# A change to a kernel

A Trainium2 kernel in Tile. Each change is traced through the code before it is run; then its result is given, and at the end why.

## The inputs

From the reference program:

~~~python
D_MODEL = 1024
BATCH = 1
SEQ = 2048
DEPTH = 2
DEC_BATCH = 8
DEC_SEQ = 1
PAST_LEN = 16384
PAGE_SIZE = 128
N_META = 16
W_BRANCH = 512
D_MIX = 3 * W_BRANCH
CONV_W = 4
RG_BLOCKS = 8
RG_BLOCK = W_BRANCH // RG_BLOCKS
RG_C = 8.0
RET_HEADS = 4
RET_DK = W_BRANCH // RET_HEADS
RET_CHUNK = 64
ROPE_BASE = 10000.0
GDN_HEADS = 4
GDN_DK = W_BRANCH // GDN_HEADS
GDN_CHUNK = 64
EPS = 1e-6
DEEPNORM_ALPHA = (2.0 * DEPTH) ** 0.25
DEEPNORM_BETA = (8.0 * DEPTH) ** -0.25
D_IN = 10 * W_BRANCH + 2 * GDN_HEADS
kernel_name = "hymba_rglru_retention_gdn_deepnorm_step"
_drawn_inputs = setup_inputs
def setup_inputs(seed: int = 0) -> dict:
    key = jax.random.key(seed)
    ks = jax.random.split(key, 32)
    nrm = jax.random.normal
    f32 = jnp.float32
    a_init = jax.random.uniform(ks[12], (DEPTH, W_BRANCH), f32, 0.9, 0.999)
    dt = jnp.exp(jax.random.uniform(ks[16], (DEPTH, GDN_HEADS), f32, math.log(1e-3), math.log(1e-1)))
    return {
        "x_prompt": nrm(ks[0], (BATCH, SEQ, D_MODEL), f32),
        "x_sample": nrm(ks[1], (DEC_BATCH, DEC_SEQ, D_MODEL), f32),
        "state_rglru_h": 0.5 * nrm(ks[2], (DEPTH, DEC_BATCH, W_BRANCH), f32),
        "state_rglru_conv": nrm(ks[3], (DEPTH, DEC_BATCH, CONV_W - 1, W_BRANCH), f32),
        "state_ret": 0.5 * nrm(ks[4], (DEPTH, DEC_BATCH, RET_HEADS, RET_DK, RET_DK), f32),
        "state_gdn_conv": nrm(ks[5], (DEPTH, DEC_BATCH, CONV_W - 1, 3 * W_BRANCH), f32),
        "state_gdn": 0.1 * nrm(ks[6], (DEPTH, DEC_BATCH, GDN_HEADS, GDN_DK, GDN_DK), f32),
        "meta_tokens": nrm(ks[7], (N_META, D_MODEL), f32),
        "w_in": nrm(ks[8], (DEPTH, D_MODEL, D_IN), f32) * D_MODEL ** -0.5,
        "rg_conv_w": nrm(ks[9], (DEPTH, CONV_W, W_BRANCH), f32) * CONV_W ** -0.5,
        "rg_conv_b": 0.01 * nrm(ks[10], (DEPTH, W_BRANCH), f32),
        "rg_w_a": nrm(ks[11], (DEPTH, RG_BLOCKS, RG_BLOCK, RG_BLOCK), f32) * RG_BLOCK ** -0.5,
        "rg_b_a": 0.01 * nrm(ks[13], (DEPTH, W_BRANCH), f32),
        "rg_w_x": nrm(ks[14], (DEPTH, RG_BLOCKS, RG_BLOCK, RG_BLOCK), f32) * RG_BLOCK ** -0.5,
        "rg_b_x": 0.01 * nrm(ks[15], (DEPTH, W_BRANCH), f32),
        "rg_lambda": jnp.log(a_init) - jnp.log1p(-a_init),
        "ret_gn_w": 1.0 + 0.02 * nrm(ks[17], (DEPTH, W_BRANCH), f32),
        "ret_gn_b": 0.01 * nrm(ks[18], (DEPTH, W_BRANCH), f32),
        "gdn_conv_w": nrm(ks[19], (DEPTH, CONV_W, 3 * W_BRANCH), f32) * CONV_W ** -0.5,
        "gdn_a_log": jnp.log(jax.random.uniform(ks[20], (DEPTH, GDN_HEADS), f32, 1.0, 16.0)),
        "gdn_dt_bias": dt + jnp.log(-jnp.expm1(-dt)),
        "gdn_norm_w": 1.0 + 0.02 * nrm(ks[21], (DEPTH, GDN_DK), f32),
        "w_out": nrm(ks[22], (DEPTH, D_MIX, D_MODEL), f32) * (D_MIX ** -0.5) * DEEPNORM_BETA,
        "ln_w": 1.0 + 0.02 * nrm(ks[23], (DEPTH, D_MODEL), f32),
        "ln_b": 0.01 * nrm(ks[24], (DEPTH, D_MODEL), f32),
    }
def setup_inputs(seed=0):
    import zlib
    import numpy as np
    out = dict(_drawn_inputs(seed))
    spreads = {}
    factors = {'meta_tokens': 2.703,
     'rg_b_a': 21.722,
     'rg_b_x': 8.0,
     'ret_gn_w': 21.335,
     'ret_gn_b': 42.05,
     'gdn_norm_w': 32.931}
    for name, (base, spread) in spreads.items():
        noise = np.random.default_rng([zlib.crc32(name.encode()), seed]).standard_normal(out[name].shape)
        drawn = base * np.exp(spread * noise) if base else spread * noise
        out[name] = __import__('jax').numpy.asarray(drawn.astype(out[name].dtype))
    for name, factor in factors.items():
        out[name] = (out[name] * factor).astype(out[name].dtype)
    return out
~~~

## The kernel

This version passes the check below. Parts that the changes do not touch are left out, as marked.

~~~python
from contextlib import ExitStack
import concourse.bass as bass
import concourse.tile as tile
from concourse import mybir
from concourse._compat import with_exitstack
F32 = mybir.dt.float32
F32R = mybir.dt.float32r
BF = mybir.dt.bfloat16
AF = mybir.ActivationFunctionType
OP = mybir.AluOpType
AX = mybir.AxisListType.X
PSUM = bass.MemoryType.PSUM
DEPTH = 2
NP = 2064
NS = 8
T = NP + NS
NM = 16
D = 1024
EPS = 1e-6
ALPHA = (2.0 * DEPTH) ** 0.25
GAM = [1.0 - 2.0 ** (-5.0 - h) for h in range(4)]
SCK = 128.0 ** -0.5
HALF = 1024
STAGES = ("K0 K1 K2 K3 A0 B0 A1 C0 C1 B1 A2 C2 C3 B2 A3 B3".split(), "K0 K1 K2 K3 A0 B0 A1 C0 B1 C1 B2 C2 B3 C3 A2 A3".split())
NEG = -32768.0
_C = {}
_off = 0
for _n, _w in (("ident", 128), ("m1", 128), ("minc", 128), ("ind", 2), ("ones", 1), ("ones128", 1),
               ("maskc", 64), ("negm", 64), ("dret", 512), ("kdec", 4), ("kdect", 4), ("epsr", 4),
               ("valid", 9), ("swap", 128), ("id64", 64), ("sel", 8), ("sel32", 32)):
    _C[_n] = (_off, _off + _w)
    _off += _w
NCONST = _off
_V = {}
_off = 0
for _n, _w in (("rgcw", 16), ("rgcb", 4), ("ba", 4), ("bx", 4), ("lam", 4), ("gnw", 4), ("gnb", 4),
               ("gcw", 48), ("nw", 1)):
    _V[_n] = (_off, _off + _w)
    _off += _w
NVEC = _off
class Pump:
    def __init__(self):
        self.q, self.left, self.wait, self.credit = [], 0, 0, 0.0
        self.aux, self.aux_rate, self.aux_credit = [], 0.0, 0.0
    def begin(self, n, delay=10):
        self.left, self.wait, self.credit = n - delay, delay, 0.0
    def add(self, gen, n):
        self.q.append([gen, n])
    def add_aux(self, gen, rate):
        self.aux.append([gen, 1])
        self.aux_rate = rate
    @staticmethod
    def _step(q):
        try:
            next(q[0][0])
            q[0][1] = max(1, q[0][1] - 1)
        except StopIteration:
            q.pop(0)
    def tick(self):
        if self.wait:
            self.wait -= 1
        elif self.q:
            self.credit += sum(n for _, n in self.q) / max(1, self.left)
            while self.credit >= 1 and self.q:
                self.credit -= 1
                self._step(self.q)
        self.left -= 1
        if self.aux:
            self.aux_credit += self.aux_rate
            while self.aux_credit >= 1 and self.aux:
                self.aux_credit -= 1
                self._step(self.aux)
    def drain(self):
        while self.q:
            self._step(self.q)
    def drain_aux(self):
        while self.aux:
            self._step(self.aux)
class Blk:
    def __init__(self, i, c0, n):
        self.i, self.c0, self.n = i, c0, n
BLKS = ([Blk(0, 0, 512), Blk(1, 512, 512)], [Blk(0, 0, 384), Blk(1, 384, 384), Blk(2, 768, 280)])
@with_exitstack
def hymba_step(ctx: ExitStack, tc: tile.TileContext, x0t, x0, win, wab, wout, wg, vec, fbc, const, rope,
               rgh0, convb, sret, sgdn,
               o_y, o_hp, o_hs, o_cp, o_cs, o_rp, o_rs, o_gp, o_gs):
    nc = tc.nc
    V, A, PE, G, SP = nc.vector, nc.scalar, nc.tensor, nc.gpsimd, nc.sync
    cst = ctx.enter_context(tc.tile_pool(name="cst", bufs=1))
    lay = ctx.enter_context(tc.tile_pool(name="lay", bufs=1))
    wk = ctx.enter_context(tc.tile_pool(name="wk", bufs=1))
    sm = ctx.enter_context(tc.tile_pool(name="sm", bufs=1))
    psum = ctx.enter_context(tc.tile_pool(name="psum", bufs=1, space=PSUM))
    mix_c = [0, HALF, NP, T]
    mix_d = [tc.dram_tile([12, 128, mix_c[i + 1] - mix_c[i]], F32, name=f"mix_d{i}") for i in range(3)]
    x1_d = [tc.dram_tile([min(128, T - c), D], F32, name=f"x1_d{c}") for c in range(0, T, 128)]
    kt_d = tc.dram_tile([4, 128, HALF + 24], F32, name="kt_d")
    dt_d = tc.dram_tile([4, 128, 9 * 64], F32, name="dt_d")
    row_d = tc.dram_tile([2 * DEPTH * 4, NS * 128], F32, name="row_d")
    ct = cst.tile([128, NCONST], F32, name="ct")
    def C(name):
        a, b = _C[name]
        return ct[:, a:b]
    ident = C("ident")
    ones_l = C("ones").to_broadcast([128, 128])
    mean_l = C("ones128").to_broadcast([128, 128])
    identb = cst.tile([128, 128], BF, name="identb")
    negb = cst.tile([128, 64], BF, name="negb")
    m1r = cst.tile([128, 128], F32R, name="m1r")
    dret = C("dret").rearrange("p (h i) -> p h i", h=4)
    NW = 2
    W0 = NW * 2048
    X0 = W0 + 128
    arena = cst.tile([128, X0 + 16 * 1048], F32R, name="arena")
    ttbd = cst.tile([128, 4, 128], F32, name="ttbd")
    G.memset(ttbd, 0.0)
    attb = [cst.tile([128, 4, 128], F32, name=f"attb{i}") for i in range(2)]
    for a in attb:
        G.memset(a, 0.0)
    st_g = [cst.tile([128, 128], F32, name=f"stg{h}") for h in range(4)]
    st_r = [cst.tile([128, 128], F32, name=f"str{h}") for h in range(4)]
    carry = cst.tile([128, 16, 3], F32, name="carry")
    hcar = cst.tile([128, 4], F32, name="hcar")
    def pt(name="pt"):
        return psum.tile([128, 512], F32, tag="pt", name=name, bufs=2)
    def pj():
        return psum.tile([128, 512], F32, tag="pj", name="pj", bufs=2)
    def pz2():
        return psum.tile([128, 1024], F32, tag="pz", name="pz", bufs=1)
    def p1(tag):
        return psum.tile([128, 512], F32, tag=tag, name=tag, bufs=1)
    def big(tag, name=None, n=1052, dt=F32, bufs=2):
        return wk.tile([128, n], dt, tag=tag, name=name or tag, bufs=bufs)
    def small(name, shape, bufs=1):
        return sm.tile(shape, F32, tag=name, name=name, bufs=bufs)
    def softplus(out, x, P, n, pre):
        work = wk.tile([128, 4, 64], F32, tag="gm", name=pre, bufs=2)
        e, s, q, r = (work[:P, i, :n] for i in range(4))
        V.scalar_tensor_tensor(out=e, in0=x, scalar=-1.0, in1=x, op0=OP.mult, op1=OP.max)
        A.activation(e, e, AF.Exp, scale=-1.0)
        V.tensor_scalar(r, e, 2.0, None, op0=OP.add)
        V.reciprocal(r, r)
        V.tensor_tensor(s, e, r, op=OP.mult)
        V.tensor_tensor(q, s, s, op=OP.mult)
# ... lines 145 to 147 left out
        V.scalar_tensor_tensor(out=r, in0=r, scalar=1.0, in1=s, op0=OP.add, op1=OP.mult)
        V.tensor_scalar(e, x, 0.0, None, op0=OP.max)
        V.scalar_tensor_tensor(out=out, in0=r, scalar=2.0, in1=e, op0=OP.mult, op1=OP.add)
    pump = Pump()
    SLABS = dict(K=(28,), A=(0, 4), B=(8, 12, 16, 20), C=(24, 32, 36))
    order = [(l, j + int(st[1])) for l in range(DEPTH) for sb in range(2) for st in STAGES[sb]
             for j in SLABS[st[0]]]
    nsl = len(order) // DEPTH
    cur = dict(fetched=0, split=0, used=0, raw=None, ahead=False)
    def fetch():
        l, j = order[cur["fetched"]]
        cur["raw"] = big("raw", n=1024, bufs=1)
        SP.dma_start(cur["raw"], win[l, j].rearrange("p k e -> p (k e)"))
        cur["fetched"] += 1
    def split(sub=G):
        s = cur["split"] % NW
        w = arena[:, s * 2048:(s + 1) * 2048].rearrange("p (a c) -> p a c", a=2)
        A.copy(w[:, 0], cur["raw"])
        sub.tensor_tensor(w[:, 1], cur["raw"], w[:, 0].bitcast(F32), op=OP.subtract)
        cur["split"] += 1
        if cur["fetched"] % nsl:
            fetch()
    hook = dict(pre=None, post=None, last=None)
    def slab():
        s = cur["used"] % NW
        cur["used"] += 1
        cur["ahead"] = cur["split"] == cur["used"] and cur["used"] % nsl
        if cur["used"] % (nsl // 2) == 0:
            hook["last"]()
        return arena[:, s * 2048:(s + 1) * 2048].rearrange("p (a k e) -> p a k e", a=2, k=8)
    def xview(b):
        return arena[:, X0 + 16 * b.c0:X0 + 16 * (b.c0 + b.n)].rearrange(
            "p (a k c) -> p a k c", a=2, k=8)
    def proj(w, b, m=128):
# ... lines 182 to 185 left out
        for k in range(8):
            for e, (a, c) in enumerate(((0, 0), (0, 1), (1, 0))):
                PE.matmul(ps[:m, :b.n], w[:, a, k], xv[:, c, k], start=(k + e == 0), stop=(k + e == 9))
                pump.tick()
        if cur["ahead"]:
            cur["ahead"] = False
            split()
        if hook["post"]:
            hook["post"](b.i)
        return ps
    class XLoad:
        def __init__(self, l, sb):
            self.l, self.t0, self.staged, self.done, self.tile = l, sb * HALF, 0, 0, {}
            self.pieces = []
            for b in BLKS[sb]:
                if l == 0:
                    self.pieces += [(b, 4 * e) for e in range(2)]
                else:
                    self.pieces += [(b, d0) for d0 in range(0, b.n, 256)]
        def stage(self):
            i = self.staged
            if i == len(self.pieces):
                return
            self.staged += 1
            b, e = self.pieces[i]
            st = wk.tile([128, 2048], F32, tag=("ap", "tab")[i % 2], name="xraw", bufs=1)
            self.tile[i] = st
            t = self.t0 + b.c0
            if self.l == 0:
                st = st.rearrange("p (k c) -> p k c", k=4)
                for k in (0, 2):
                    SP.dma_start(st[:, k:k + 2, :b.n], x0t[:, e + k:e + k + 2, t:t + b.n])
            else:
                for j in range(2):
                    n = min(128, b.n - e - 128 * j)
                    if n > 0:
                        SP.dma_start(st[:n, 1024 * j:1024 * j + 1024], x1_d[(t + e) // 128 + j])
        def block(self, i):
            while self.done < len(self.pieces) and self.pieces[self.done][0].i == i:
                b, e = self.pieces[self.done]
                while self.staged <= self.done:
                    self.stage()
                st = self.tile.pop(self.done)
                xv = xview(b)
                if self.l == 0:
# ... lines 231 to 238 left out
                else:
                    for j in range(2):
                        n = min(128, b.n - e - 128 * j)
                        d0 = e + 128 * j
                        for q in range(2 if n > 0 else 0):
# ... lines 244 to 251 left out
                            if (j, q) != (1, 1):
                                yield
                self.done += 1
                self.stage()
                yield
    nxt = {}
    def layer(l):
        vt = lay.tile([128, NVEC], F32, name="vt", tag="vt")
        SP.dma_start(vt, vec[l])
        def VV(name):
            a, b = _V[name]
            return vt[:, a:b]
        fb = lay.tile([128, 8], F32, name="fb", tag="fb")
        SP.dma_start(fb, fbc[l:l + 1, 0:8].to_broadcast([128, 8]))
        cb = lay.tile([128, 16, 3, NS], F32, name="cb", tag="cb")
        SP.dma_start(cb, convb[l])
        cs = lay.tile([128, 16, NS], F32, name="cs", tag="cs")
        G.dma_start(o_cs[l, :, :, 0:2, :], convb[l, :, :, 1:3, :])
        h0 = lay.tile([128, 4, NS], F32, name="h0", tag="h0")
        SP.dma_start(h0, rgh0[l])
        hba = lay.tile([128, 8], F32, name="hba", tag="hba")
        V.tensor_scalar(hba, vt[:, _V["ba"][0]:_V["bx"][1]], 0.5, None, op0=OP.mult)
        gcw = lay.tile([128, 48], F32, name="gcw", tag="gcw")
        V.tensor_scalar(gcw, VV("gcw"), 0.5, None, op0=OP.mult)
        sp4 = lay.tile([128, 2, 4], F32, name="sp4", tag="sp4")
# ... lines 277 to 280 left out
        nea = lay.tile([128, 4], F32, name="nea", tag="nea")
        A.activation(nea, fb[:, 0:4], AF.Exp)
        V.tensor_scalar(nea, nea, -1.0, None, op0=OP.mult)
        rab = wk.tile([128, 128], F32, tag="junk", name="rab", bufs=1)[:, :64].rearrange("p (k e) -> p k e", k=8)
        wabt = arena[:, W0:W0 + 128].rearrange("p (k e) -> p k e", k=8)
        SP.dma_start(rab, wab[l])
        A.copy(wabt[:, :, 0:8], rab)
        V.tensor_tensor(wabt[:, :, 8:16], rab, wabt[:, :, 0:8].bitcast(F32), op=OP.subtract)
# ... lines 289 to 293 left out
        def sblock(sb):
# ... lines 295 to 297 left out
            NT = 8 if sb == 0 else 9
# ... lines 299 to 304 left out
            def x_ahead(i):
                pump.drain_aux()
                for _ in xl.block(i):
                    pass
                if i + 1 < len(blks):
                    pump.add_aux(xl.block(i + 1), 5 / 24)
            def conv(j, w, taps, bias, c, mid=None):
                ur = big("ur")
                A.copy(ur[:, 0:3], carry[:, j])
                for b in blks:
                    ps = proj(w, b)
                    A.copy(ur[:, 3 + b.c0:3 + b.c0 + b.n], ps[:, :b.n])
                    if bias is None:
                        A.activation(c[:, b.c0:b.c0 + b.n], ps[:, :b.n], AF.Copy, scale=taps[3])
                    else:
                        A.activation(c[:, b.c0:b.c0 + b.n], ps[:, :b.n], AF.Identity, scale=taps[3], bias=bias)
                    if mid and b.i == 0:
                        mid()
                for q in range(3):
# ... lines 324 to 329 left out
                if samp:
                    A.copy(cs[:, j], ur[:, 3 + s0:3 + ts])
                return c
            def gate(w, mid=None):
                g = big("g")
                for b in blks:
                    ps = proj(w, b)
                    gs = g[:, b.c0:b.c0 + b.n]
                    A.activation(gs, ps[:, :b.n], AF.Tanh, scale=0.5)
                    V.scalar_tensor_tensor(out=gs, in0=gs, scalar=1.0, in1=ps[:, :b.n],
                                           op0=OP.add, op1=OP.mult)
                    if mid and b.i == 0:
                        mid()
                return g
            def silu_of(c):
                t = big("cc", "th", bufs=1)
                A.activation(t[:, :ts], c[:, :ts], AF.Tanh)
                V.scalar_tensor_tensor(out=c[:, :ts], in0=t[:, :ts], scalar=1.0, in1=c[:, :ts],
                                       op0=OP.add, op1=OP.mult)
            def put_mix(r, y, n):
                G.dma_start(mix_d[sb][r], y[:, :np_])
                if n > np_:
                    G.dma_start(mix_d[2][r], y[:, np_:n])
# ... lines 353 to 358 left out
            ggp = sm.tile([128, 2, 9, 4], F32R, tag="ggp", name="ggp", bufs=1)
# ... lines 360 to 373 left out
            def gates_proj(bs):
                if not gab_:
                    gab_.append(big("ur", "gab"))
                for b in bs:
                    ps = pj()
                    xv = xview(b)
                    for k in range(8):
                        for c in range(2):
                            PE.matmul(ps[:16, :b.n], wabt[:, k], xv[:, c, k], start=(k + c == 0), stop=(k + c == 8))
                    A.copy(gab_[0][:16, b.c0:b.c0 + b.n], ps[:16, :b.n])
# ... lines 384 to 434 left out
            def keys(h):
                kT = big("kT")
                conv(8 + h, slab(), [gcw[:, 12 * q + 4 + h:12 * q + 5 + h] for q in range(4)], None, kT,
                     mid=None if h else lambda: gates_proj(blks[:1]))
                pump_next(keys_bg(h, kT), 4 + 2 * len(tl))
            def keys_bg(h, kT):
                dt = wk.tile([128, 9, 64], F32, tag="dt", name="dt", bufs=1)
                for t4, nt, R in tl:
                    m = min(64, R)
                    gm, gl = (wk.tile([128, 4, 64], F32R, tag="gm", name="gm", bufs=2) for _ in range(2))
# ... lines 445 to 459 left out
                for t4, nt, R in tl:
# ... lines 461 to 471 left out
                    gm = wk.tile([128, 4, 64], F32, tag="gm", name="gm", bufs=2)
# ... lines 473 to 479 left out
            def scales():
                V.tensor_scalar(nb2[:, :NT], ssk[:, :NT], EPS, None, op0=OP.add)
                V.reciprocal(nb2[:, :NT], nb2[:, :NT])
                A.activation(rk[:, :NT], nb2[:, :NT], AF.Sqrt)
                V.tensor_tensor(brk[:, :NT], bt[:, :NT], rk[:, :NT], op=OP.mult)
                V.scalar_tensor_tensor(out=nb2[:, :NT], in0=bt[:, :NT], scalar=-1.0, in1=nb2[:, :NT],
                                       op0=OP.mult, op1=OP.mult)
                V.tensor_tensor(kcs[:, :NT], nb2[:, :NT], egc[:, :NT], op=OP.mult)
            def solve(a_, nbs, t_, prod, P, n):
                G.memset(t_[:P], 0.0)
                V.memset(t_.rearrange("p i j -> p (i j)")[:P, 0:32 * n:33], 1.0)
                for i in range(1, n):
                    pr = prod[:P, :i * i].rearrange("p (c j) -> p c j", c=i)
                    V.scalar_tensor_tensor(out=pr, in0=a_[:P, i:i + 1, 0:i].to_broadcast([P, i, i]),
                                           scalar=nbs[:P, i:i + 1],
                                           in1=t_[:P, 0:i, 0:i].rearrange("p j c -> p c j"),
                                           op0=OP.mult, op1=OP.mult)
                    V.tensor_reduce(out=t_[:P, i, 0:i], in_=pr, axis=AX, op=OP.add)
                    for _ in range(1 + (i >= 16) + (i >= 24)):
                        yield
            def inverses():
# ... lines 501 to 506 left out
                a_ = wk.tile([128, 32, 32], F32, tag="q", name="as_", bufs=2)
# ... lines 508 to 518 left out
                for q in range(2):
                    s = slice(16 * q, 16 * q + 16)
                    pg = pt("pg").rearrange("p (s c) -> p s c", c=32)
                    gt = wk.tile([128, 16, 32], F32, tag="gm2", name="gt", bufs=1)
# ... lines 523 to 541 left out
                if samp:
# ... lines 543 to 548 left out
                    t_ = wk.tile([128, 16, 32], F32, tag="gm2", name="gt", bufs=1)
                    G.memset(t_[:32], 0.0)
                    prod = wk.tile([128, 256], F32, tag="gm", name="prod", bufs=2)
# ... lines 552 to 567 left out
            def chainlink(*gens):
                for x in gens:
                    for _ in x:
                        yield
            def weave(a, b, n):
                k = 0
                for _ in a:
                    yield
                    k += 1
                    if k % n == 0 and next(b, 0) is None:
                        yield
                for _ in b:
                    yield
            def delta_bg(h, qT, kT, vT, g):
                dt = wk.tile([128, 9, 64], F32, tag="dt", name="dt", bufs=1)
# ... lines 583 to 592 left out
                S = st_g[h]
                class Group:
                    pass
                def alloc(i):
# ... lines 597 to 602 left out
                    elif i == 1:
                        kv2 = wk.tile([128, 2, 2, 4, 128], F32, tag="ap", name="kv2", bufs=1)
                        q.kk, q.uv = kv2[:, 0], kv2[:, 1]
                    else:
                        tk = wk.tile([128, 2, 2, 1, 128], F32, tag="tk", name="tk", bufs=1)
# ... lines 608 to 614 left out
                def prep(q):
# ... lines 616 to 623 left out
                    def inv_t(i):
                        return ttbd[:R, i, :R] if R == 128 else tth
# ... lines 626 to 669 left out
                    for i in range(nt):
                        jk = wk.tile([128, 128], F32, tag="junk", name="jk", bufs=1)
# ... lines 672 to 706 left out
                def outs(q):
                    nt, R = q.nt, q.R
                    po = p1("po").rearrange("p (t c) -> p t c", t=4)
                    for i in range(nt):
                        PE.matmul(po[:R, i], q.at[:R, i] if R == 128 else q.at, q.uv[:R, 1, i], start=True, stop=True,
                                  skip_group_check=True)
                    V.tensor_tensor(q.o[:R, :nt], q.o[:R, :nt], po[:R, :nt], op=OP.add)
                    for i in range(nt):
                        jk = wk.tile([128, 128], F32, tag="junk", name="jk", bufs=1)
                        A.activation(jk[:R], q.o[:R, i], AF.Square, accum_out=sso[:R, q.t4 + i:q.t4 + i + 1])
                    yield
                def norm(q):
                    nt, R, c0 = q.nt, q.R, q.c0
                    V.tensor_tensor(q.o[:R, :nt], q.o[:R, :nt],
                                    sso[:R, q.t4:q.t5].unsqueeze(2).to_broadcast([R, nt, 128]), op=OP.mult)
                    yield
                    pn = pt("pno").rearrange("p (t c) -> p t c", t=4)
                    for i in range(nt):
                        PE.transpose(pn[:, i, :R], q.o[:R, i], C("swap") if R == 128 else ident[:R, :R])
                    gv = g[:, c0:c0 + nt * R].rearrange("p (t c) -> p t c", t=nt)
                    V.scalar_tensor_tensor(out=gv, in0=pn[:, :nt, :R], scalar=VV("nw"), in1=gv,
                                           op0=OP.mult, op1=OP.mult)
                    yield
# ... lines 730 to 753 left out
            def outer(sv, vcol, kcol, row, dec, dst):
# ... lines 755 to 757 left out
                vr = wk.tile([128, 128], F32, tag="junk", name="vr", bufs=1)[:NS]
# ... lines 759 to 770 left out
            def fl(x):
                return x.rearrange("p h b -> p (h b)")
            def samples_delta(swork):
# ... lines 774 to 786 left out
                for h in range(4):
                    sv = wk.tile([128, 2, NS, 128], F32, tag="ap", name="sv", bufs=1)
# ... lines 789 to 820 left out
            def samples_ret(swork):
# ... lines 822 to 829 left out
                for h in range(4):
                    sv = wk.tile([128, 2, NS, 128], F32, tag="tab", name="sv", bufs=1)
# ... lines 832 to 857 left out
            def rot(w, out):
                tb = tabs[0]
                sw = big("ur", "sw")
                for b in blks:
                    bs = slice(b.c0, b.c0 + b.n)
                    ps = proj(w, b)
                    A.copy(sw[0:64, bs], ps[64:128, :b.n])
                    A.copy(sw[64:128, bs], ps[0:64, :b.n])
                    V.tensor_tensor(out[:, bs], ps[:, :b.n], tb[:, 0, bs], op=OP.mult)
                V.tensor_tensor(sw[:, :ts], sw[:, :ts], tb[:, 1, :ts], op=OP.mult)
                V.tensor_tensor(out[:, :ts], out[:, :ts], sw[:, :ts], op=OP.add)
            def retention(h):
                if h == 0:
                    tabs[0] = wk.tile([128, 2, 1048], F32, tag="tab", name="tabs", bufs=1)
# ... lines 872 to 886 left out
            def retention_bg(h, qT, kT, vT, g):
                S = st_r[h]
# ... lines 889 to 896 left out
                def alloc(gi):
# ... lines 898 to 904 left out
                    else:
                        tk = wk.tile([128, 2, 2, 1, 128], F32, tag="tk", name="tk", bufs=1)
# ... lines 907 to 978 left out
            def rglru(i):
# ... lines 980 to 982 left out
                wgt = lay.tile([128, 2, 128], F32, name="wgt", tag="wgt", bufs=1)
# ... lines 984 to 992 left out
            def rglru_gates(i, c, wgt, rx):
                r, x_ = big("a1", "r", bufs=1), big("a2", "ix", bufs=1)
                ch, cl = big("a3", "ch", dt=F32R, bufs=1), big("a4", "cl", dt=F32R, bufs=1)
                wv = wk.tile([128, 2, 2, 128], F32R, tag="tk", name="wv", bufs=1)
# ... lines 997 to 1018 left out
            def rglru_scan(i, rx, g):
# ... lines 1020 to 1022 left out
                A.activation(s[:, :ts], r[:, :ts], AF.Tanh, scale=sp4[:, 1, i:i + 1], bias=sp4[:, 1, i:i + 1])
                A.activation(r[:, :ts], r[:, :ts], AF.Exp, scale=sp4[:, 0, i:i + 1], bias=sp4[:, 0, i:i + 1])
                G.tensor_tensor(y[:, :ts], r[:, :ts], r[:, :ts], op=OP.mult)
                yield
                V.scalar_tensor_tensor(out=s[:, :ts], in0=y[:, :ts], scalar=1.0, in1=s[:, :ts],
                                       op0=OP.add, op1=OP.mult)
                yield
                A.activation(s[:, :ts], s[:, :ts], AF.Sqrt, scale=0.25)
                V.tensor_tensor(x_[:, :ts], x_[:, :ts], s[:, :ts], op=OP.mult)
                V.tensor_tensor_scan(out=s[:, :np_], data0=r[:, :np_], data1=x_[:, :np_],
# ... lines 1033 to 1041 left out
                yield
            after = []
            def pump_next(gen, n):
                after.append((gen, n))
            stages = dict(A=rglru, B=retention, C=delta, K=keys)
            nmm = 24 * len(blks)
            def tail_x(i):
                if i == 0:
                    pump.add_aux(nxt["x"].block(0), 4 / 24)
            def last_slab():
                if sb == 0:
                    nxt["x"] = XLoad(l, 1)
                    nxt["x"].stage()
                    nxt["x"].stage()
                    hook["post"] = tail_x
                else:
                    nxt["o"] = o_load(0)
                    hook["post"] = wo_free
            hook["last"] = last_slab
            n_inv = sum(len(SLABS[st[0]]) for st in STAGES[sb][4:STAGES[sb].index("C0")])
            for i_st, st in enumerate(STAGES[sb]):
                if st == STAGES[1][-1] and samp:
                    wo_load(l)
                if st == "K0":
# ... lines 1066 to 1070 left out
                if st == "C0":
                    pump.drain_aux()
                pump.begin(nmm * len(SLABS[st[0]]))
                stages[st[0]](int(st[1]))
                hook["post"] = None
                pump.drain()
                if st == "K0":
                    hook["pre"] = None
                    gates_c()
                    ap = wk.tile([128, 8, 4, 64], F32, tag="ap", name="ap", bufs=1)
                    tt = wk.tile([128, 32, 32], F32, tag="tt", name="tt", bufs=1)
                    t21 = wk.tile([128, 32, 32], F32, tag="t21", name="t21", bufs=1)
                    apt = None
                    if samp:
                        apt = sm.tile([32, 16, 32], F32, tag="apt", name="apt", bufs=1)
                        G.memset(apt, 0.0)
                for gen, n in after:
                    pump.add(gen, n)
                after.clear()
            if samp:
                samples["ret"], samples["delta"] = samples_ret, samples_delta
# ... lines 1092 to 1097 left out
        def o_load(ri):
            r0, R = rows[ri]
            M = R if R == 128 else 32
            ma = big("ur", "ma", n=1024).rearrange("p (k c) -> p k c", k=8)
            mb = wk.tile([128, 512], F32, tag=("dt", "tk")[ri % 2], name="mb", bufs=1).rearrange("p (k c) -> p k c", k=4)
# ... lines 1103 to 1105 left out
            for i in range(3):
                c0, c1 = max(r0, mix_c[i]), min(r0 + R, mix_c[i + 1])
                if c0 < c1:
                    mv_ = mix_d[i].rearrange("k p c -> p k c")[:, :, c0 - mix_c[i]:c1 - mix_c[i]]
                    SP.dma_start(ma[:, :, c0 - r0:c1 - r0], mv_[:, 0:8])
                    SP.dma_start(mb[:, :, c0 - r0:c1 - r0], mv_[:, 8:12])
            xr = big("kT", "xr", n=1024) if ri else wk.tile([128, 1024], F32, tag="ap", name="xr", bufs=1)
            if l == 0:
                SP.dma_start(xr[:R], x0[r0:r0 + R, :])
            else:
                for i in range(r0 // 128, (r0 + R - 1) // 128 + 1):
                    c0, c1 = max(r0, 128 * i), min(r0 + R, 128 * i + 128)
                    SP.dma_start(xr[c0 - r0:c1 - r0], x1_d[i][c0 - 128 * i:c1 - 128 * i])
            return ma, mb, xr
        def o_split(ri, ma, mb, xr):
            r0, R = rows[ri]
            M = R if R == 128 else 32
            ah = wk.tile([128, 8, 128], F32R, tag="g", name="ah", bufs=2)
            al = wk.tile([128, 8, 128], F32R, tag="raw" if ri % 2 and ri < 14 else "tt", name="al", bufs=1)
            bh = wk.tile([128, 2, 4, 128], F32R, tag=("t21", "cc")[ri % 2], name="bh", bufs=1)
            if R == 128:
                pair = (ah, al, ma), (bh[:, 0], bh[:, 1], mb)
            else:
                al = al.rearrange("p k (a c) -> p (k a) c", c=64)[:, :12].rearrange("p k (a c) -> p k a c", a=2)
                pair = (al[:, :8, 0], al[:, :8, 1], ma[:, :, :M]), (al[:, 8:, 0], al[:, 8:, 1], mb[:, :, :M])
            for hi, lo, src in pair:
                A.copy(hi, src)
                V.tensor_tensor(lo, src, hi.bitcast(F32), op=OP.subtract)
            wo = wos["tiles"]
            def parts(k):
                mh, ml = (ah[:, k], al[:, k]) if k < 8 else (bh[:, 0, k - 8], bh[:, 1, k - 8])
                return (mh, wo[k][0]), (mh, wo[k][1]), (ml, wo[k][0])
            return al, parts
        samples = {}
        for sb in range(2):
            sblock(sb)
        wo = wos["tiles"]
        pump.begin(144, 0)
        ln = []
        for ri, (r0, R) in enumerate(rows):
            last = ri == len(rows) - 1
            if R < 128:
                pump.drain()
                pump.drain_aux()
            if ri == 14 and l + 1 < DEPTH:
                nxt["x"] = XLoad(l + 1, 0)
                nxt["x"].stage()
# ... lines 1153 to 1158 left out
            al, parts = cur_p
            if not last:
                nxt_t = o_load(ri + 1)
            ps2 = [pj(), p1(("po", "pd")[ri % 2])]
            if R < 128:
                for d in range(2):
# ... lines 1165 to 1168 left out
                sm4 = wk.tile([128, 1024], F32, tag="ap", name="sm4", bufs=1)
                for d in range(2):
                    A.copy(sm4[:64, 512 * d:512 * d + 512], ps2[d][:64])
                ps2 = [pj(), p1(("po", "pd")[(ri + 1) % 2])]
                for d in range(2):
                    PE.matmul(ps2[d][:R], C("sel32")[:64, :R], sm4[:64, 512 * d:512 * d + 512], start=True, stop=True)
            elif last and l + 1 < DEPTH:
                ks = [2, 3, 4, 5, 6, 0, 1, 7, 8, 9, 10, 11]
                for i, k in enumerate(ks):
                    for d in range(2):
                        for e, (m_, w_) in enumerate(parts(k)):
                            PE.matmul(ps2[d], m_, w_[:, 512 * d:512 * d + 512], start=(i + e == 0),
                                      stop=(i == 11 and e == 2))
                            pump.tick()
                    if k == 6:
# ... lines 1184 to 1186 left out
            else:
                for d in range(2):
                    for i, k in enumerate(WO_ORDER):
                        for e, (m_, w_) in enumerate(parts(k)):
                            PE.matmul(ps2[d], m_, w_[:, 512 * d:512 * d + 512], start=(i + e == 0),
                                      stop=(i == 11 and e == 2))
                            pump.tick()
                    if d == 0 and not last:
                        nxt_p = o_split(ri + 1, *nxt_t)
            if R < 128:
                nxt_p = o_split(ri + 1, *nxt_t)
            if not last:
                cur_t, cur_p = nxt_t, nxt_p
            if ri == 1:
                pump.drain()
                SP.dma_start(o_hp[l], hcar)
                SP.dma_start(o_hs[l], h0)
                SP.dma_start(o_cp[l], carry)
                SP.dma_start(o_cs[l, :, :, 2, :], cs)
                pump.begin(11 * 72)
                swork = wk.tile([128, 512], F32, tag="gm2", name="swork", bufs=1)
                pump.add(samples["delta"](swork), 22)
                pump.add_aux(samples["ret"](swork), 22 / (10 * 72))
            if ri == 0:
                pump.drain()
                for tag, c in (("a4", 8), ("a1", 1032)):
                    t_ = wk.tile([128, 1024], F32, tag=tag, name="ln", bufs=1)
                    SP.dma_start(t_, fbc[l:l + 1, c:c + 1024].to_broadcast([128, 1024]))
                    ln.append(t_)
            yy = big("a2", "yy", n=1024, bufs=1)
            st = small("lst", [128, 2, 6], bufs=2)
# ... lines 1218 to 1225 left out
            V.tensor_scalar(rs[:R], mv[:R, 1:2], EPS, None, op0=OP.add)
            A.activation(rs[:R], rs[:R], AF.Sqrt)
            V.reciprocal(rs[:R], rs[:R])
            yo = big("a3", "yo", n=1024, bufs=1)
            end = last and l == DEPTH - 1
            halves = [slice(0, 512), slice(512, 1024)] if end else [slice(0, 1024)]
            for dd in halves:
                V.scalar_tensor_tensor(out=yo[:R, dd], in0=yy[:R, dd], scalar=mv[:R, 0:1], in1=ln[0][:R, dd],
                                       op0=OP.subtract, op1=OP.mult)
            for dd in halves:
                V.scalar_tensor_tensor(out=yo[:R, dd], in0=yo[:R, dd], scalar=rs[:R], in1=ln[1][:R, dd],
                                       op0=OP.mult, op1=OP.add)
                dst = o_y[r0 - NM:r0 - NM + R] if l == DEPTH - 1 else x1_d[r0 // 128]
                (SP if end else G).dma_start(dst[:, dd], yo[:R, dd])
        pump.drain_aux()
    wos = {}
    WO_ORDER = [10, 11, 3, 4, 5, 6, 7, 8, 9, 2, 0, 1]
    def wo_load(l):
        raws, wo = [], {}
        wos["tiles"] = wo
        def stage(i):
            if i < 12:
                raws.append(big(("kT", "kT", "raw")[i % 3], "raw", n=1024, bufs=(2, 2, 1)[i % 3]))
                SP.dma_start(raws[i], wout[l, WO_ORDER[i]])
        def gen(lo, hi):
            for i in range(lo, hi):
                k = WO_ORDER[i]
                if k < 10:
                    wh, wl = arena[:, 2048 * k:2048 * k + 1024], arena[:, 2048 * k + 1024:2048 * k + 2048]
                else:
                    wh = wk.tile([128, 1024], F32R, tag=("q", "v")[k - 10], name="wh", bufs=2)
                    wl = wk.tile([128, 1024], F32R, tag=("q", "v")[k - 10], name="wl", bufs=2)
                A.copy(wh, raws[i])
                V.tensor_tensor(wl, raws[i], wh.bitcast(F32), op=OP.subtract)
                wo[k] = (wh, wl)
                if i == 0:
                    stage(2)
                stage(i + 3)
                yield
        stage(0)
        stage(1)
        wos["gen"] = gen
        pump.add_aux(gen(0, 2), 2 / 60)
    def wo_free(i):
        lo, hi = ((2, 4), (4, 7), (7, 12))[i]
        pump.drain_aux()
        if i < 2:
            pump.add_aux(wos["gen"](lo, hi), (hi - lo + 0.5) / 24)
        else:
            for _ in wos["gen"](lo, hi):
                pass
    nxt["x"] = XLoad(0, 0)
    fetch()
    nxt["x"].stage()
    nxt["x"].stage()
    SP.dma_start(ct, const)
    split(V)
    V.tensor_copy(identb, ident)
    V.tensor_copy(negb, C("negm"))
    V.tensor_copy(m1r, C("m1"))
    for l in range(DEPTH):
        layer(l)
def _consts():
    import numpy as np
    f = np.float32
    p = np.arange(128)
    c = np.zeros((128, NCONST), f)
    def put(name, a):
        c[:, _C[name][0]:_C[name][1]] = np.asarray(a, np.float64).reshape(128, -1)
    same = (p[:, None] // 64) == (p[None, :] // 64)
    put("ident", np.eye(128))
    put("m1", same & (p[:, None] > p[None, :]))
    put("minc", same & (p[:, None] <= p[None, :]))
    put("ind", np.stack([p < 64, p >= 64], 1))
    put("ones", np.ones(128))
    put("ones128", np.full(128, 1.0 / 128))
    i = np.arange(64)
    put("maskc", (p[:, None] % 64) <= i[None, :])
    put("negm", NEG * ((p[:, None] % 64) > i[None, :]))
    g = np.array(GAM)
    j = p[:, None, None].astype(np.float64)
    put("dret", np.where(p[:, None, None] <= p[None, None, :], SCK * g[None, :, None] ** (-(j + 1.0)), 0.0))
    put("kdec", SCK * g[None, :] ** (127.0 - p[:, None]))
    put("kdect", SCK * g[None, :] ** np.maximum(15.0 - p[:, None], 0.0))
    put("epsr", EPS * g[None, :] ** (-2.0 * (p[:, None] + 1.0)))
    v = np.ones((128, 9))
    v[16:, 8] = 0.0
    put("valid", v)
    put("swap", np.eye(128)[(p + 64) % 128])
    put("id64", (p[:, None] % 64) == i[None, :])
    put("sel", (p[:, None] % 8) == np.arange(8))
    put("sel32", (p[:, None] % 32) == np.arange(32))
    half = 64
    inv = (f(10000.0) ** (-np.arange(half, dtype=f) / f(half))).astype(f)
    pos = np.concatenate([np.arange(NP, dtype=f), np.full(NS, 16384, f)])
    ang = (pos[None, :] * inv[:, None]).astype(f).astype(np.float64)
    co, si = np.cos(ang).astype(f), np.sin(ang).astype(f)
    rope = np.stack([np.concatenate([co, co]), np.concatenate([-si, si])], 1)
    return c, np.ascontiguousarray(rope.astype(f))
def kernel(**inputs):
    import numpy as np
    import concourse.bacc as bacc
    from concourse.bass_utils import run_bass_kernel_spmd as run
    a = {k: np.asarray(v) for k, v in inputs.items()}
    L = DEPTH
    x0 = np.concatenate([a["meta_tokens"], a["x_prompt"][0], a["x_sample"][:, 0]], 0)
    x0t = x0.T.reshape(8, 128, T).transpose(1, 0, 2)
    w = a["w_in"]
# ... lines 1334 to 1336 left out
    wg = np.zeros((L, 128, 4, 2, 128), np.float32)
    for e, n in enumerate(("rg_w_a", "rg_w_x")):
        for b in range(8):
            o = 64 * (b % 2)
            wg[:, o:o + 64, b // 2, e, o:o + 64] = a[n][:, b]
    def chan(v):
        v = v.reshape(L, -1, v.shape[-1] // 128, 128)
        return v.transpose(0, 3, 1, 2).reshape(L, 128, -1)
    vec = np.concatenate([chan(a[n].reshape(L, -1, a[n].shape[-1])) for n in (
        "rg_conv_w", "rg_conv_b", "rg_b_a", "rg_b_x", "rg_lambda", "ret_gn_w", "ret_gn_b",
        "gdn_conv_w", "gdn_norm_w")], -1)
# ... lines 1348 to 1353 left out
    sgdn = a["state_gdn"].transpose(0, 2, 3, 1, 4)
    ins = dict(x0t=x0t, x0=x0, win=win, wab=wab, wout=wout, wg=wg, vec=vec, fbc=fbc, const=const, rope=rope,
               rgh0=rgh0, convb=convb, sret=sret, sgdn=sgdn)
    outs = dict(y=(2056, 1024), hp=(L, 128, 4), hs=(L, 128, 4, NS), cp=(L, 128, 16, 3), cs=(L, 128, 16, 3, NS),
                rp=(L, 4, 128, 128), rs=(L, 4, 128, NS, 128), gp=(L, 4, 128, 128), gs=(L, 4, 128, NS, 128))
    nc = bacc.Bacc("TRN2", target_bir_lowering=False, num_devices=1)
    arrays, args = {}, []
    for n, v in ins.items():
        v = np.ascontiguousarray(v)
        arrays["in_" + n] = v
        args.append(nc.dram_tensor("in_" + n, v.shape, mybir.dt.from_np(v.dtype), kind="ExternalInput").ap())
    for n, s in outs.items():
        args.append(nc.dram_tensor("out_" + n, s, F32, kind="ExternalOutput").ap())
    with tile.TileContext(nc) as tc:
        hymba_step(tc, *args)
    r = run(nc, [arrays], core_ids=[0]).results[0]
    o = {n: np.asarray(r["out_" + n]) for n in outs}
    y = o["y"]
    hp = o["hp"].transpose(0, 2, 1).reshape(L, 1, 512)
# ... lines 1373 to 1377 left out
    c = np.ascontiguousarray
    return (c(y[None, :2048]), c(y[2048:, None]), c(hp), c(cp[..., :512]), c(o["rp"][:, None]), c(cp[..., 512:]),
            c(o["gp"][:, None]), c(hs), c(cs[..., :512]), c(rs), c(cs[..., 512:]), c(gs))
~~~

## The check

Each version is built for the chip and then run in the instruction-level simulator with its race detector on. The run must end, and the outputs must be finite and agree with the reference within bounds. A version can fail by a data race, a semaphore race, a deadlock, NaN or inf, wrong values, a read of memory that it has not written, or a refusal by the build. The simulator fills memory that was never written with NaN and refuses most reads of bytes that still belong to an earlier tile. Tile gives a tile its slot at its first write; tiles of one tag take their slots in the order in which the code first writes them, while other ready work may be reordered; a deadlock over slots is found when the kernel is built.

## Change 1, to the kernel above

~~~diff
--- before.py
+++ after.py
@@ -38,6 +38,157 @@
     _V[_n] = (_off, _off + _w)
     _off += _w
 NVEC = _off
+class Op:
+    __slots__ = ("eng", "name", "emit", "cost", "after", "succ", "left", "ready", "nbytes", "func", "port", "start", "end")
+    def __init__(self, eng, name, emit):
+        self.eng, self.name, self.emit = eng, name, emit
+        self.succ, self.left, self.ready, self.nbytes, self.func, self.port = [], 0, 0.0, 0, None, False
+class Recorder:
+    SETS = {"Exp": 0, "Tanh": 0, "Sqrt": 1}
+    SLACK = {"PE": 0.12, "DVE": 0.07, "ACT": 0.07, "POOL": 0.1, "SP": 0.05}
+    def __init__(self):
+        self.ops, self.key, self.count, self.acc = [], {}, {}, {}
+    def tile(self, pool, tag, bufs, x):
+        n = self.count.get((pool, tag), 0)
+        self.count[pool, tag] = n + 1
+        self.key[x.tensor.name] = (pool, tag, n % bufs)
+        return x
+    def span(self, x):
+        k = self.key.get(x.tensor.name, x.tensor.name)
+        row = 1
+        for s in x.tensor.shape[1:]:
+            row *= s
+        space = str(x.space)
+        if bass.MemoryType.DRAM in space:
+            lo = x.offset
+            return k, 0, 1, lo, lo + 1 + sum(abs(s) * (n - 1) for s, n in x.ap)
+        lo = x.offset % row
+        p0 = x.offset // row
+        hi = lo + 1 + sum(abs(s) * (n - 1) for s, n in list(x.ap)[1:])
+        if bass.MemoryType.PSUM in space:
+            return k, 0, 128, lo // 512, (hi + 511) // 512
+        return k, p0, p0 + x.ap[0][1], lo, hi
+    def touch(self, i, x, write, preds):
+        k, p0, p1, lo, hi = self.span(x)
+        old = self.acc.get(k, [])
+        keep = []
+        for r in old:
+            if r[0] < p1 and p0 < r[1] and r[2] < hi and lo < r[3]:
+                if write or r[5]:
+                    preds.add(r[4])
+                if write and p0 <= r[0] and r[1] <= p1 and lo <= r[2] and r[3] <= hi:
+                    continue
+            keep.append(r)
+        keep.append((p0, p1, lo, hi, i, write))
+        self.acc[k] = keep
+    def note(self, eng, name, emit, args, kw):
+        op = Op(eng, name, emit)
+        i = len(self.ops)
+        self.ops.append(op)
+        aps = [x for x in args if hasattr(x, "ap")]
+        outs = [kw[k] for k in ("out", "accum_out") if k in kw]
+        ins = [v for k, v in kw.items() if k not in ("out", "accum_out") and hasattr(v, "ap")]
+        if "out" not in kw:
+            outs, aps = outs + aps[:1], aps[1:]
+        ins = aps + ins
+        preds = set()
+        for x in ins:
+            self.touch(i, x, False, preds)
+        for x in outs:
+            self.touch(i, x, True, preds)
+        preds.discard(i)
+        op.left = len(preds)
+        op.after = preds
+        for p in preds:
+            self.ops[p].succ.append(i)
+        if name == "activation":
+            op.func = next((self.SETS.get(a.name) for a in args if isinstance(a, type(AF.Exp))), None)
+        op.cost = self.cost(op, outs[0], ins, kw)
+    def cost(self, op, out, ins, kw):
+        n, eng = out.free_size(), op.eng
+        if eng == "PE":
+            m = ins[0].free_size()
+            if op.name == "transpose":
+                return 0.107 * max(m, out.free_size()) / 128 + 0.002
+            if ins[0].dtype == F32:
+                return 2 * (max(n, m, 24) / 1200 + 0.004)
+            return max(n, 64) / 2400 + 0.0135
+        if op.name == "dma_start":
+            op.nbytes = out.nbytes() if callable(out.nbytes) else out.nbytes
+            return 0.06 if eng == "SP" else 0.55
+        n = max([n] + [x.free_size() for x in ins if x.free_size() <= 2048])
+        if eng == "ACT":
+            return 0.165 + 0.00083 * n + 0.09 * (len(ins) > 1) + 0.19 * ("accum_out" in kw)
+        if eng == "POOL":
+            op.port = op.name == "tensor_tensor"
+            return 0.1 + n * {"tensor_tensor": 0.00225, "memset": 0.00083}.get(op.name, 0.0011)
+        op.port = sum(bass.MemoryType.PSUM not in str(x.space) and x.free_size() >= 8 for x in ins) > 1
+        step = max((abs(x.ap[-1][0]) for x in ins if len(x.ap) > 1), default=1)
+        return 0.15 + 0.00104 * n * (2 if step > 1 else 1) + 0.05 * (len(ins) > 2)
+    def order(self):
+        import heapq
+        t = dict.fromkeys(("PE", "DVE", "ACT", "POOL", "SP"), 0.0)
+        wait = {e: [] for e in t}
+        here = {e: [] for e in t}
+        pool, dma, func, out = 0.0, 0.0, None, []
+        for i, op in enumerate(self.ops):
+            if not op.left:
+                heapq.heappush(wait[op.eng], (0.0, i))
+        while True:
+            best = None
+            for e in t:
+                w, h = wait[e], here[e]
+                while w and w[0][0] <= t[e]:
+                    heapq.heappush(h, heapq.heappop(w)[1])
+                s = t[e] if h else w[0][0] if w else None
+                if s is not None and (best is None or s < best[0]):
+                    best = s, e
+            if best is None:
+                break
+            start, e = best
+            t[e] = max(t[e], start)
+            while wait[e] and wait[e][0][0] <= t[e]:
+                heapq.heappush(here[e], heapq.heappop(wait[e])[1])
+            i = heapq.heappop(here[e])
+            op = self.ops[i]
+            cost = op.cost
+            if e == "DVE" and op.port and pool > start:
+                cost += pool - start
+            if op.func is not None and op.func != func:
+                func, cost = op.func, cost + 1.28
+            t[e] = end = start + cost
+            if op.name == "dma_start":
+                dma = max(dma, start + 0.3) + op.nbytes / 3.0e5
+                end = max(dma, start + 1.6) + 0.3
+            elif e == "PE":
+                end += 0.2
+            elif op.port and e == "POOL":
+                pool = end
+            op.start, op.end = start, t[e]
+            out.append(i)
+            for j in op.succ:
+                q = self.ops[j]
+                same = q.eng == e and op.name != "dma_start"
+                q.ready = max(q.ready, t[e] if same else end + self.SLACK[q.eng])
+                q.left -= 1
+                if not q.left:
+                    heapq.heappush(wait[q.eng], (q.ready, j))
+        assert len(out) == len(self.ops)
+        return out
+    def issue(self):
+        for i in self.order():
+            self.ops[i].emit()
+class Engine:
+    def __init__(self, rec, name, eng):
+        self._r, self._n, self._e = rec, name, eng
+    def __getattr__(self, op):
+        f = getattr(self._e, op)
+        return lambda *args, **kw: self._r.note(self._n, op, lambda: f(*args, **kw), args, kw)
+class Pool:
+    def __init__(self, rec, name, pool):
+        self.r, self.n, self.p = rec, name, pool
+    def tile(self, shape, dt, tag, name, bufs=1):
+        return self.r.tile(self.n, tag, bufs, self.p.tile(shape, dt, tag=tag, name=name, bufs=bufs))
 class Pump:
     def __init__(self):
         self.q, self.left, self.wait, self.credit = [], 0, 0, 0.0
@@ -85,12 +236,14 @@
                rgh0, convb, sret, sgdn,
                o_y, o_hp, o_hs, o_cp, o_cs, o_rp, o_rs, o_gp, o_gs):
     nc = tc.nc
-    V, A, PE, G, SP = nc.vector, nc.scalar, nc.tensor, nc.gpsimd, nc.sync
+    rec = Recorder()
+    V, A, PE, G, SP = (Engine(rec, n, e) for n, e in (
+        ("DVE", nc.vector), ("ACT", nc.scalar), ("PE", nc.tensor), ("POOL", nc.gpsimd), ("SP", nc.sync)))
     cst = ctx.enter_context(tc.tile_pool(name="cst", bufs=1))
-    lay = ctx.enter_context(tc.tile_pool(name="lay", bufs=1))
-    wk = ctx.enter_context(tc.tile_pool(name="wk", bufs=1))
-    sm = ctx.enter_context(tc.tile_pool(name="sm", bufs=1))
-    psum = ctx.enter_context(tc.tile_pool(name="psum", bufs=1, space=PSUM))
+    lay = Pool(rec, "lay", ctx.enter_context(tc.tile_pool(name="lay", bufs=1)))
+    wk = Pool(rec, "wk", ctx.enter_context(tc.tile_pool(name="wk", bufs=1)))
+    sm = Pool(rec, "sm", ctx.enter_context(tc.tile_pool(name="sm", bufs=1)))
+    psum = Pool(rec, "psum", ctx.enter_context(tc.tile_pool(name="psum", bufs=1, space=PSUM)))
     mix_c = [0, HALF, NP, T]
     mix_d = [tc.dram_tile([12, 128, mix_c[i + 1] - mix_c[i]], F32, name=f"mix_d{i}") for i in range(3)]
     x1_d = [tc.dram_tile([min(128, T - c), D], F32, name=f"x1_d{c}") for c in range(0, T, 128)]
@@ -1285,6 +1438,8 @@
     V.tensor_copy(m1r, C("m1"))
     for l in range(DEPTH):
         layer(l)
+    with tc.manual_schedule():
+        rec.issue()
 def _consts():
     import numpy as np
     f = np.float32
~~~

### Trace

1. The hunks in order.
- Hunk 1 adds `Op`, `Recorder`, `Engine` and `Pool`. Calls are stored as closures, predecessors are computed from access spans, and a time model makes a new order.
- Hunk 2 wraps the five engines in `Engine`, and wraps `lay`, `wk`, `sm` and `psum` in `Pool`. `cst` and the DRAM tiles stay raw. No shape, tag or buffer count changes.
- Hunk 3 emits all stored instructions at the end, inside `tc.manual_schedule()`, in the order `Recorder.order` chose.

2. Are operands classified correctly? In `tensor_tensor(q, s, s, op=...)` there is no `out` key, so `aps[:1]` is the output and the rest are inputs. `activation(..., scale=AP, bias=AP, accum_out=AP)` puts scale and bias in `ins` and `accum_out` in `outs`. `tensor_reduce(out=, in_=)` and `matmul(ps, w, x)` also sort correctly. `PE.transpose(pn, in, ident)` gives one output and two inputs. In-place operands appear in both lists, and `preds.discard(i)` removes the self edge. This closes.

3. Can deferred emission change an operand? The lambda holds `f`, `args` and `kw` of that one `__getattr__` call, so there is no late binding to a loop variable. The generators and the pump run at recording time. Values such as `cur["raw"]` are read when the call is recorded. This closes at `lambda: f(*args, **kw)`.

4. PSUM accumulation. `span` returns partitions 0 to 128 and banks `lo // 512` to `(hi + 511) // 512`. A `pj` tile has row 512, so its range is (0, 1). The 24 matmuls of `proj` write the same span, so each depends on the one before. The first is `start=True` and the last is k=7, e=2 with `k + e == 9`, and their order is kept. A reader of the bank is ordered against each write. The Trainium skill's PSUM page asks for guarding by bank and quadrant. Whole-bank spans are stricter, so the new order cannot interleave groups that the recorded order keeps apart in a bank.

5. DRAM and raw tiles. `x1_d`, `mix_d`, `dt_d` and `kt_d` are keyed by tensor name, with flat low and high bounds that over-approximate strided views. Store to load is therefore an edge: the `yo` store to `x1_d[...]` precedes its `SP.dma_start(st[:n, ...], x1_d[...])`. `arena` is keyed by name with column ranges, so a slab overwrite waits for matmuls on the same columns. These data hazards close.

6. Does pruning in `touch` lose an edge? A record is dropped only when a write covers it, and that write took an edge from it through `preds.add(r[4])`, since `write` is true. Later overlapping accesses meet the covering write. No data edge is lost.

7. What about tile lifetimes? `tile` stores `(pool, tag, n % bufs)` and nothing more. `touch` adds an edge only under `r[0] < p1 and p0 < r[1] and r[2] < hi and lo < r[3]`. The first write to a new tile in a slot thus waits only for accesses of the old tile at overlapping columns. Tile's lifetime is the whole tile: the slot is freed after all accessors, and the new tile takes it at its first write. Do the two agree? They agree only where the new tile's first write overlaps, directly or through a chain, every late access of the old one.

8. Test on `conv` and `big("ur")`. The new first write is `A.copy(ur[:, 0:3], carry[:, j])`. Old readers that start near column 0 overlap it. The `cs` copy reads `3 + s0` onward, but it has a lower index on ACT and its producer is an ACT copy, so the heap normally takes it first. This site is probably harmless.

9. Test on `XLoad.stage`, tags `ap` and `tab`, one buffer each. In layer 0, piece 0 uses `ap`, piece 1 `tab` and piece 2 `ap` again. Each tile gets two DMAs, `st[:, k:k + 2, :b.n]` for k=0 and k=2. With a row of 2048 split as k=4, c=512, the k=0 DMA spans columns 0 to about 1024 and the other one 1024 to 2048. In layer 1, j=0 loads 0:1024 and j=1 loads 1024:2048.

10. Run layer 1, block 0 (n=512), pieces d0=0 (`ap`) and d0=256 (`tab`), then block 1's first piece (`ap`). `block` walks `for j in range(2)`, then q, with a `yield` between the parts. After piece 0, `self.stage()` records the next `ap` DMA. In recorded order it follows every part. In `order()`, however, the j=0 DMA has WAR edges only to accesses in columns 0:1024. The consuming lines are left out, but the j/q split and the yields between parts indicate that each part reads its own half.

11. Which is emitted first? SP costs 0.06 per DMA and has its own time `t["SP"]`, so it takes a ready DMA at once. The j=1 transposes are on PE behind matmuls of lower index, and PE and PSUM copies take longer. As soon as the j=0 reads finish, the heap can give SP the new tile's first write before the old tile's j=1 reads enter `out`. Nothing in `order` compares tiles.

12. Other sites have the same form. `conv` writes `c[:, b.c0:b.c0 + b.n]` per block, so block 0 of a new `q`, `kT` or `v` tile can be emitted while a background stage still has to read later columns of the tile two allocations back. `gate` and `rot` write per block too. `norm` reads `g[:, c0:c0 + nt * R]` by group, although the whole-width store in `put_mix` guards `g`. With thousands of greedy choices, one inversion somewhere is likely.

13. What does an inversion do? `rec.issue()` emits in this order under manual scheduling. With `bufs=1`, the new `ap` tile needs the slot at its first write, yet the old tile has accessors still later in the list. Its release comes after them, so the new write waits on a release placed behind it. If a later reader needs the new tile's progress on its queue, the wait is a cycle. Whether `manual_schedule` tolerates this for the order chosen here is not checked, which leaves doubt.

14. Operand rules and space: no new instruction, tile or byte is added, and each call goes to the engine it had before. The helper reads `x.space` and `x.ap`, whose builder types are unseen and not charged.

15. Forecast: data edges hold, but slot lifetimes are tracked by overlapping region only. The likeliest first failure is a slot deadlock found at build, from a first write placed before the previous tile's last reads. A pass would need manual scheduling to tolerate partial reuse or the time model never to invert the two, with `XLoad`'s first-half DMA the riskiest access.

Verdict before the run: it deadlocks (chance of passing: 37 in 100).

### Result

The version deadlocked.

~~~text
DeadlockException: Deadlock detected!
Tile ur_173 (needed by I-3853, InstTensorCopy from kernel.py::186) is waiting for a slot of tag 'ur' (without tag= or offset=, a tile's tag is its name) of pool 'wk' (bufs=2); all of that tag's slots are held by gab_145, ur_140.
Tile tabs_231 (needed by I-3880, InstDMACopy from kernel.py::186) is waiting for a slot of tag 'tab' of pool 'wk' (bufs=1); all of that tag's slots are held by xraw_142.
If the tiles on a line above must be live at the same time, raise bufs= for their tag or give some of them another tag.
  line 1522, in kernel: with tile.TileContext(nc) as tc:
~~~

## Trying a fix

Step 7 found this fault: `touch` orders a reused slot by overlapping region, while Tile frees the whole tile. In the message, `ur_173` finds both 'ur' slots held by `ur_140` and `gab_145`, and `tabs_231` finds the single 'tab' slot held by `xraw_142`. A repair must order whole lifetimes for every tag.

~~~diff
--- before.py
+++ after.py
@@ -48,12 +48,10 @@
     SLACK = {"PE": 0.12, "DVE": 0.07, "ACT": 0.07, "POOL": 0.1, "SP": 0.05}
     def __init__(self):
-        self.ops, self.key, self.count, self.acc = [], {}, {}, {}
+        self.ops, self.key, self.use, self.acc = [], {}, {}, {}
     def tile(self, pool, tag, bufs, x):
-        n = self.count.get((pool, tag), 0)
-        self.count[pool, tag] = n + 1
-        self.key[x.tensor.name] = (pool, tag, n % bufs)
+        self.key[x.tensor.name] = (pool, tag, bufs)
         return x
     def span(self, x):
-        k = self.key.get(x.tensor.name, x.tensor.name)
+        k = x.tensor.name
         row = 1
         for s in x.tensor.shape[1:]:
@@ -71,4 +69,6 @@
     def touch(self, i, x, write, preds):
         k, p0, p1, lo, hi = self.span(x)
+        if k in self.key:
+            self.use.setdefault(k, []).append((i, write))
         old = self.acc.get(k, [])
         keep = []
@@ -176,5 +176,22 @@
         assert len(out) == len(self.ops)
         return out
+    def lifetimes(self):
+        slots = {}
+        for k, use in sorted(self.use.items(), key=lambda x: x[1][0][0]):
+            pool, tag, bufs = self.key[k]
+            held = slots.setdefault((pool, tag), [])
+            if len(held) >= bufs:
+                old = min(held, key=lambda o: self.use[o][-1][0])
+                held.remove(old)
+                last = {r[4] for r in self.acc[old]}
+                for j in sorted({i for i, write in use if write}):
+                    op = self.ops[j]
+                    for p in sorted(last - op.after):
+                        self.ops[p].succ.append(j)
+                        op.after.add(p)
+                        op.left += 1
+            held.append(k)
     def issue(self):
+        self.lifetimes()
         for i in self.order():
             self.ops[i].emit()
~~~

Every write of a new tile now follows all accesses of the tile it replaces, so the emitted order never holds more than `bufs` tiles of a tag. Pruned records stay ordered through the writes that covered them. Risks are a cycle if recorded lifetimes already overlap too far, which the length assert would catch, tensor names that are not unique, and an operand that `note` misses or a semaphore problem that the deadlock hid. The closed lifetime hole outweighs them. Chance of passing: 72 in 100.

The patched version passed the check.

The run confirms that whole-tile lifetimes close the deadlock; the patched version was not run on a chip. The patch cures the fault: `lifetimes` covers every tag of the wrapped pools, and the printed lines make no tile outside them that reuses a slot. It bars a new tile from starting while its predecessor is still in use, which Tile's slot rule forbids anyway unless another slot of the tag is free. It picks the predecessor from recorded order, so a write may wait although another slot of the tag is free in the new order. Keying by tensor name and picking the slot by last use were not tested alone.

## Why change 1 failed

The deciding rule is Tile's and is the one that step 7 states: a new tile takes its slot at its first write, and the slot is free only after every access of the old tile, whatever columns either touches. Before the change nothing had to model this: the engines were called directly and Tile did the scheduling. The deadlock shows that `manual_schedule` did not move the instructions out of such a wait. The lines that read `ur_140`, `gab_145` and `xraw_142` in this part of the kernel are left out, so the message shows which tiles held the slots but not which access came too late.

On a chip. The build stops while the instructions are being ordered, so no program exists and nothing reaches a chip.

The trace in hindsight. Step 7 decided it, and step 13 carried it to the slot wait. Step 8's "This site is probably harmless" is contradicted: in the printed lines only `conv` makes a tile named `ur`, and such a tile was left without a slot. The step tested only the `cs` copy, which runs under `if samp:`. Step 15's "`XLoad`'s first-half DMA the riskiest access" is not what the message names: there an `XLoad` tile is the holder, not the waiter. Steps 10 to 12 rested on left-out reader lines and on guessed timing. The result answers step 13's doubt for this order only: under manual scheduling a first write still waits for a free slot, and here the waits could not be met. The patched version showed no second fault.

To carry over. When a kernel is reordered by its own dependency recorder, check that whichever write of a new tile comes first in the new order waits for all accesses of the tile whose slot it takes, whatever columns they touch. Check also that the new order never keeps more tiles of a tag live than the tag has slots.
